# A change to a kernel

A Trainium2 kernel in Tile for eight cores. Each change is traced through the code before it is run; then its result is given, and at the end why.

## The inputs

From the reference program:

~~~python
D_MODEL = 1024
BATCH = 1
SEQ = 512
DEPTH = 2
CHUNK = 64
QBLOCK = 128
EPS = 1e-6
ADA_STD = 0.2
D_FF = 4 * D_MODEL
MIX_A = D_MODEL // 2
POOL_WINDOWS = (2, 4, 8, 16)
POOL_GROUPS = len(POOL_WINDOWS)
POOL_CH = MIX_A // POOL_GROUPS
MIX_B = D_MODEL - MIX_A
SSM_GROUP = 16
SSM_GROUPS = MIX_B // SSM_GROUP
SSM_STATE = 64
DT_MIN = 1e-3
DT_MAX = 1e-1
HEAD_DIM = 64
C_HEADS = (D_MODEL // 2) // HEAD_DIM
D_HEADS = (D_MODEL // 2) // HEAD_DIM
C_W = C_HEADS * HEAD_DIM
D_W = D_HEADS * HEAD_DIM
IDX_HEADS = 8
IDX_DIM = 64
IDX_SCALE = (IDX_HEADS ** -0.5) * (IDX_DIM ** -0.5)
TOPK_MAX = 256
IN_CD_WIDTHS = (C_W, C_W, C_W, IDX_HEADS * IDX_DIM, IDX_DIM, IDX_HEADS, D_W, D_W, D_W)
IN_CD = sum(IN_CD_WIDTHS)
N_EVEN = (DEPTH + 1) // 2
N_ODD = DEPTH // 2
kernel_name = "hybrid_pool_s5_dsa_stickbreak_trunk"
_drawn_inputs = setup_float32
def setup_float32(seed: int = 0) -> dict:
    key = jax.random.key(0)
    ks = jax.random.split(key, 26)
    f32 = jnp.float32
    nrm = lambda k, shape, s: jax.random.normal(k, shape, f32) * s
    D = D_MODEL
    G, P, C = SSM_GROUPS, SSM_STATE, SSM_GROUP
    return {
        "x": nrm(ks[0], (BATCH, SEQ, D), 1.0),
        "c": nrm(ks[1], (BATCH, D), 1.0),
        "norm_g": 1.0 + nrm(ks[2], (DEPTH, 2, D), 0.1),
        "ada_w": nrm(ks[3], (DEPTH, 2, D, 3 * D), ADA_STD * D ** -0.5),
        "ada_b": nrm(ks[4], (DEPTH, 2, 3 * D), 0.01),
        "mlp_w1": nrm(ks[5], (DEPTH, D, D_FF), D ** -0.5),
        "mlp_w2": nrm(ks[6], (DEPTH, D_FF, D), D_FF ** -0.5),
        "ab_w_in": nrm(ks[7], (N_EVEN, D, MIX_A + MIX_B), D ** -0.5),
        "ab_w_out": nrm(ks[8], (N_EVEN, MIX_A + MIX_B, D), (MIX_A + MIX_B) ** -0.5),
        "pool_w": nrm(ks[9], (N_EVEN, POOL_GROUPS, POOL_CH, POOL_CH), POOL_CH ** -0.5),
        "pool_scale": 1.0 + nrm(ks[10], (N_EVEN, MIX_A), 0.1),
        "ssm_lam_re": -0.5 + nrm(ks[11], (N_EVEN, G, P), 0.01),
        "ssm_lam_im": jnp.pi * jnp.arange(P, dtype=f32) + nrm(ks[12], (N_EVEN, G, P), 0.01),
        "ssm_log_dt": jax.random.uniform(ks[13], (N_EVEN, G), f32, math.log(DT_MIN), math.log(DT_MAX)),
        "ssm_b_re": nrm(ks[14], (N_EVEN, G, P, C), (2 * C) ** -0.5),
        "ssm_b_im": nrm(ks[15], (N_EVEN, G, P, C), (2 * C) ** -0.5),
        "ssm_c_re": nrm(ks[16], (N_EVEN, G, C, P), (2 * P) ** -0.5),
        "ssm_c_im": nrm(ks[17], (N_EVEN, G, C, P), (2 * P) ** -0.5),
        "ssm_d": nrm(ks[18], (N_EVEN, MIX_B), 1.0),
        "glu_w": nrm(ks[19], (N_EVEN, MIX_B, MIX_B), MIX_B ** -0.5),
        "glu_b": nrm(ks[20], (N_EVEN, MIX_B), 0.01),
        "cd_w_in": nrm(ks[21], (N_ODD, D, IN_CD), D ** -0.5),
        "cd_w_out": nrm(ks[22], (N_ODD, C_W + D_W, D), (C_W + D_W) ** -0.5),
        "final_g": 1.0 + nrm(ks[23], (D,), 0.1),
    }
def setup_float32(seed=0):
    import zlib
    import numpy as np
    out = dict(_drawn_inputs(seed))
    spreads = {}
    factors = {'ssm_lam_re': 64.0,
     'ssm_b_re': 3.076,
     'ssm_b_im': 3.373,
     'ssm_c_re': 3.248,
     'ssm_c_im': 3.056,
     'glu_b': 25.979}
    for name, (base, spread) in spreads.items():
        noise = np.random.default_rng([zlib.crc32(name.encode()), seed]).standard_normal(out[name].shape)
        drawn = base * np.exp(spread * noise) if base else spread * noise
        out[name] = __import__('jax').numpy.asarray(drawn.astype(out[name].dtype))
    for name, factor in factors.items():
        out[name] = (out[name] * factor).astype(out[name].dtype)
    return out
def setup_inputs():
    return {k: jnp.asarray(v).astype(jnp.bfloat16) for k, v in setup_float32(0).items()}
~~~

## The kernel

This version passes the check below. Parts that the changes do not touch are left out, as marked.

~~~python
import numpy as np
import ml_dtypes
import concourse.bass as bass
from concourse import mybir
from concourse.kernels.custom_comms.mesh import (
    tile_mesh_allgather_device,
    tile_mesh_alltoall_device,
)
G8 = [list(range(8))]
AX8 = ("core_a", "core_b", "hbm")
BF = mybir.dt.bfloat16
F32 = mybir.dt.float32
I32 = mybir.dt.int32
OP = mybir.AluOpType
AF = mybir.ActivationFunctionType
X = mybir.AxisListType.X
EPS = 1e-6
NEG = -1e30
KEEP = ('pack', 'vcol2', 'vcol1', 'pscol', 'epst', 'onet', 'one_b', 'mown', 'mall', 'mtmp', 'sall', 'shb', 'gown', 'bm0', 'bm1', 'xb0', 'xf0')
def DBG(name, ap):
    pass
def input_shard_spec():
# ... lines 23 to 39 left out
def _consts():
# ... lines 41 to 51 left out
    kk = np.tile(kk[None], (128, 1))
# ... lines 53 to 58 left out
    for r in range(8):
        kaug[r, 64] = (s // 2) * 2
        kaug[r, 65] = s % 2
        for i in range(64):
            kaug[r, i] = s == 64 * r + i
        adm[r] = np.where(s // 64 <= r, 0.0, NEG)
    qaug = np.zeros((128, 8, 64), np.float32)
    q = np.arange(64)
# ... lines 67 to 82 left out
def kernel(tc, ins, outs):
    nc = tc.nc
    V, S, T, P, SY = nc.vector, nc.scalar, nc.tensor, nc.gpsimd, nc.sync
# ... lines 86 to 94 left out
    ET = mybir.EngineType
    st = contextlib.ExitStack()
    with st:
# ... lines 98 to 102 left out
        def psum(shape=(128, 512), dt=F32):
            cnt[0] += 1
            return pp.tile(list(shape), dt, name=f"ps{cnt[0]}", tag="mm")
        cur = [None]
        def sb(shape, dt, name):
            return cur[0].tile(list(shape), dt, name=name)
        def cb(shape, dt, name):
            return cp.tile(list(shape), dt, name=name)
        def wk(shape, dt, name, bufs=2):
            return wp.tile(list(shape), dt, name=name, tag=name, bufs=bufs)
        def lt(shape, dt, name, bufs):
            cnt[0] += 1
            return cur[0].tile(list(shape), dt, name=f"{name}{cnt[0]}", tag=name, bufs=bufs)
        def gt(name, shape=(128, 8, 512)):
            cnt[0] += 1
            return wp.tile(list(shape), BF, name=f"{name}{cnt[0]}", tag="gather", bufs=4)
        def bc(ap, axis, n):
            a = ap.unsqueeze(axis)
            sh = list(a.shape)
            sh[axis] = n
            return a.to_broadcast(sh)
        AGP = "R p f -> S p R f"
# ... lines 125 to 186 left out
        def load_w1(i):
            SY.dma_start(out=w1[i][:], in_=ins["mlp_w1"][i].rearrange("(k p) f -> p k f", p=128))
        def load_w2(i):
            SY.dma_start(out=w2[i][:], in_=ins["mlp_w2"][i].rearrange("(k p) f -> p k f", p=128))
# ... lines 191 to 194 left out
        sel = pack[:, 512:576]
        seld = pack[:, 576:704]
        epst = cb([128, 1], F32, "epst")
        V.memset(epst[:], EPS)
# ... lines 199 to 221 left out
        def warm(n):
            pw_ = psum()
            for _ in range(n):
                T.matmul(pw_[:], ident, pack[:, 0:512], start=True, stop=True)
# ... lines 226 to 245 left out
        def mod_mm(m):
            pm = psum([128, 4])
            for q in range(3):
                for k in range(8):
                    T.matmul(pm[:, q : q + 1], ada[m][:, k, 128 * q : 128 * q + 128], ccol[:, k : k + 1], start=(k == 0), stop=(k == 7))
            (S.copy if m else V.tensor_copy)(mown[:, 3 * m : 3 * m + 3], pm[:, 0:3])
        def m0ag():
            tile_mesh_allgather_device(tc, m0[:], mown[:, 0:3], AGP, replica_groups=G8, stream="m0")
        def finish_mod(m):
            V.tensor_copy(shb[:, m, :], mall[:, m, 0:8])
            V.scalar_tensor_tensor(sall[:, m, :], mall[:, m, 8:16], 1.0, vcol1[:, 96 + 8 * m : 104 + 8 * m], OP.add, OP.mult)
            V.tensor_scalar(gown[:, m : m + 1], mall[:, m, bass.ds(pid + 16, 1)], 1.0, None, OP.add)
            if m:
                V.tensor_copy(sown[:, m : m + 1], sall[:, m, bass.ds(pid, 1)])
                V.tensor_tensor(gsown[:, m : m + 1], gown[:, m - 1 : m], sown[:, m : m + 1], OP.mult)
# ... lines 261 to 277 left out
        MAGIC = 12582912.0
# ... lines 279 to 305 left out
        for g2 in range(2):
            h = slice(64 * g2, 64 * g2 + 64)
            src = pct[h].rearrange("p r (a g c) -> p r a g c", g=2, c=16)[:, :, :, g2, :]
            V.tensor_copy(Cc[h], src)
        def cplx(E, dst, e0, b0, b1, neg_second, E2=None):
# ... lines 311 to 320 left out
            E = E2 or E
            yield
            for g2 in range(2):
                hh = slice(64 * g2, 64 * g2 + 64)
                o = dst[hh].rearrange("p r t (a g c) -> p r a g t c", a=2, g=2)
                E.tensor_tensor(o[:, 0, :, g2], ws[0][hh], ws[1][hh], OP.subtract)
# ... lines 327 to 372 left out
        m0ag()
        for _ in cplx(P, ABz, 0, bb[:, 0], bb[:, 1], False):
            pass
        pt1 = psum([128, 128], BF)
        T.transpose(pt1[:], vec1[:], ident)
        for g2 in range(2):
            h = slice(64 * g2, 64 * g2 + 64)
            ctv = CTm[h].rearrange("p r (a g c) -> p r a g c", g=2, c=16)[:, :, :, g2, :]
            P.tensor_copy(ctv[:, 0], Cc[h, 0])
# ... lines 382 to 412 left out
        ABT = sb([64, 16, 128], BF, "ABT")
# ... lines 414 to 437 left out
        pXt = pq2.tile([128, 2, 4, 128], F32, name="pX")
        pX = pXt[:, :, 0:2, 0:64]
        for s in range(8):
            for ri in range(2):
                for a in range(2):
                    T.matmul(pX[:, a, ri, :], ABT[32 * a : 32 * a + 32, 8 * ri + 7 - s, :], u[32 * a : 32 * a + 32, s, :], start=(s == 0), stop=True, skip_group_check=True)
        fl = "p a r j -> p (a r j)"
        def rot(o, xin, first, second, outs2):
            a_ = lt([128, 2, 2, 64], F32, "rota", 1)
            b_ = lt([128, 2, 2, 64], F32, "rotb", 1)
            V.tensor_tensor(b_[:, :, 0, :], xin[:, :, 1, :], first, OP.mult)
            V.tensor_tensor(b_[:, :, 1, :], xin[:, :, 0, :], second, OP.mult)
            V.tensor_tensor(a_[:], xin, tabc[:], OP.mult)
            if outs2 is None:
                V.tensor_tensor(o, a_[:], b_[:], OP.add)
            else:
                V.tensor_tensor(o, a_[:, :, :, 0:63].rearrange("p a r j -> p (a r) j"), b_[:, :, :, 0:63].rearrange("p a r j -> p (a r) j"), OP.add)
# ... lines 455 to 478 left out
        S.copy(pwT[:], ppw[:].rearrange("p (g c) -> p g c", g=4))
        H2 = [slice(0, 256), slice(256, 512)]
        HB = slice(64, 128)
        offv = V.value_load(offt[0:1, 0:1], min_val=0, max_val=14)
# ... lines 483 to 497 left out
        py = psum([64, 8, 64])
        for d in range(8):
            T.matmul(py[:, d:8, :], Kd[:, d, :], u[:, 0 : 8 - d, :], start=(d == 0), stop=True, skip_group_check=True)
        for m in (1, 2):
            mod_mm(m)
# ... lines 503 to 506 left out
        for t in range(8):
            for a in range(2):
                for ri in range(2):
                    T.matmul(py[32 * a : 32 * a + 32, t, :], Mz[:, ri, t, 32 * a : 32 * a + 32], Hs[:, 2 * a + ri, :], start=False, stop=True, skip_group_check=True)
        yb = sb([64, 2, 8, 32], BF, "yb")
        yall = gt("yall")[0:64]
# ... lines 513 to 519 left out
        S.activation(wcomb[0:64], wob[:], AF.Copy, scale=0.5)
        for hf in range(2):
            pwf = psum([128, 4, 128])
            for q in range(4):
                r = hf * 4 + q
                T.matmul(pwf[64:128, q, :], pwT[:, r // 2, 64 * (r % 2) : 64 * (r % 2) + 64], woas[:, r // 2, :], start=True, stop=True)
            S.copy(wcomb[64:128, 4 * hf : 4 * hf + 4, :], pwf[64:128])
        warm(4)
        tile_mesh_allgather_device(tc, mtmp[:, :, 0:6], mown[:, 3:9], AGP, replica_groups=G8, stream="m0")
# ... lines 529 to 531 left out
        def bias_row(w, c0, n, m, brow):
            pbr = psum([1, 512])
            for k in range(8):
                T.matmul(pbr[:, 0:n], shb[:, m, k : k + 1], w[:, k, c0 : c0 + n], start=(k == 0), stop=(k == 7))
            S.copy(brow[0:1, c0 : c0 + n], pbr[:, 0:n])
# ... lines 537 to 564 left out
        class Stats:
            def __init__(self):
                self.sq = wk([128, 512], BF, "sq", 1)
                self.sr = wk([1, 512], BF, "sr", 1)
                self.ps = psum([1, 512])
            def square(self, src, h):
                S.activation(self.sq[:, 256 * h : 256 * h + 256], src, AF.Square)
            def total(self, h, both=False):
                hs = slice(256 * h, 256 * h + 256)
                if both:
                    hs = slice(0, 512)
                T.matmul(self.ps[:, hs], onesd[:, 0:1], self.sq[:, hs], start=True, stop=True, skip_group_check=True)
                S.copy(self.sr[:, hs], self.ps[:, hs])
            def send(self, cc, ssr, sem):
                cc.remote_dma_broadcast_einops(ssr[:], self.sr[:], remote_sem=sem, repeat="R p f -> S (R p) f")
        def wait_x(cc, ev, ssr, sems, first=0):
            for hf in range(first, 2):
                cc.wait_inc(sems[hf], 16, acquire=[ev[:, :, 256 * hf : 256 * hf + 256]])
            cc.wait_inc(sems[2], 16, acquire=[ssr[:]])
        ev = gt("ev")
        ssr = wk([8, 512], BF, "ssr")
        with tc.collective(replica_groups=G8, shared_outs=[ev[:], ssr[:]], sems=3, stream="c") as cc:
# ... lines 587 to 591 left out
            pov = []
            for hf in range(2):
                hs = H2[hf]
                po = psum([128, 256])
                for k in range(8):
                    T.matmul(po[:], wcomb[:, k, :], comb[:, k, hs], start=(k == 0), stop=(k == 7))
                pov.append(po[:].rearrange("p (t j) -> p j t", t=8))
                V.scalar_tensor_tensor(xb[:, hs].rearrange(jt, t=8), pov[hf], gsown[:, 1:2], xTs[:, hs].rearrange(jt, t=8), OP.mult, OP.add)
                cc.remote_dma_broadcast_einops(ev[:, :, hs], xb[:, hs], remote_sem=sems[hf], repeat=AGP)
                V.scalar_tensor_tensor(xf[:, hs].rearrange(jt, t=8), pov[hf], gown[:, 0:1], xT[:, hs].rearrange(jt, t=8), OP.mult, OP.add)
                stt.square(xf[:, hs], hf)
            mod_mm(3)
            bias_row(w1[0], 256, 256, 1, bm)
            stt.total(0, both=True)
            stt.send(cc, ssr, sems[2])
            wait_x(cc, ev, ssr, sems)
        tile_mesh_allgather_device(tc, mtmp2[:], mown[:, 9:12], AGP, replica_groups=G8, stream="m0")
        xfs = cb([128, 512], F32, "xfs0")
        P.tensor_scalar(xfs[:], xf[:], sown[:, 2:3], None, OP.mult)
        V.tensor_copy(w2[0][0:1, 0, 0:1], ssr[0:1, 0:1])
        with nc.allow_non_contiguous_dma(reason="head slices"):
            load_w2(0)
            SY.dma_start(out=wc[:, :, 0:64], in_=cw[:, :, bass.ds(pid * 64 + 512, 64)])
            SY.dma_start(out=wc[:, :, 64:128], in_=cw[:, :, 2048:2112])
            SY.dma_start(out=wc[:, :, 128:192], in_=cw[:, :, bass.ds(pid * 64 + 2120, 64)])
            SY.dma_start(out=wc[:, :, 192:256], in_=cw[:, :, bass.ds(pid * 64 + 2632, 64)])
            SY.dma_start(out=wc[:, :, 256:320], in_=cw[:, :, bass.ds(pid * 64 + 1024, 64)])
            SY.dma_start(out=wc[:, :, 320:384], in_=cw[:, :, bass.ds(pid * 64 + 3144, 64)])
            SY.dma_start(out=wc[:, :, 384:896], in_=cw[:, :, 1536:2048])
            SY.dma_start(out=wc[:, :, 896:904], in_=cw[:, :, 2112:2120])
            SY.dma_start(out=admr[:], in_=d_adm[bass.ds(pid, 1), :])
        pro.close()
        cur[0] = st.enter_context(tc.sbuf_pool(name="late", bufs=1, reuse_waits="tile"))
        w1[1] = sb([128, 8, 512], BF, "w1b")
        w2[1] = sb([128, 4, 1024], BF, "w2b")
        pp2 = st.enter_context(tc.psum_pool(name="psb", bufs=2))
        def psum2(shape=(128, 512), dt=F32):
            cnt[0] += 1
            return pp2.tile(list(shape), dt, name=f"pt{cnt[0]}", tag="mm2")
        def mlp_up(i, ev, ssr, first=None):
            act = [wk([128, 4, 256], BF, f"act{h}", 1) for h in range(2)]
            stdr = wk([128, 512], BF, "stdr", 1)
            pend = []
            def flush():
                for h, f, p_ in pend:
                    T.matmul(p_[:, 0:256], bm[:, 128 * f : 128 * f + 128], stdr[:, H2[h]], start=False, stop=True, skip_group_check=bool(first) and h == 0)
                    rl = wk([128, 256], BF, "rl", 3)
                    S.activation(rl[:], p_[:, 0:256], AF.Relu)
                    V.tensor_tensor(act[h][:, f, :], rl[:], rl[:], OP.mult)
                pend.clear()
            for h in range(2):
                for f in range(4):
                    sp_ = first and h == 0
                    p_ = first[f] if sp_ else psum([128, 256])
                    for k in range(8):
                        if sp_:
                            T.matmul(p_[:, 128:256], w1[i][:, k, 128 * f : 128 * f + 128], ev[:, k, 128:256], start=False, stop=True, skip_group_check=True)
                        else:
                            T.matmul(p_[:], w1[i][:, k, 128 * f : 128 * f + 128], ev[:, k, H2[h]], start=(k == 0), stop=False)
                    pend.append((h, f, p_))
                    if h == 0 and f == (0 if first else 1):
                        pms = psum()
                        T.matmul(pms[:], ones8b[0:8, :], ssr[:], start=True, stop=True)
                        ln = wk([128, 512], F32, "ln", 1)
                        S.activation(ln[:], pms[:], AF.Ln, bias=epst[:])
                        S.activation(stdr[:], ln[:], AF.Exp, scale=0.5)
                    elif h or (f == 3 and not first):
                        flush()
            return act, ln
        PC2 = [(0, 128), (128, 256), (256, 512)]
        PC3 = [(0, 256), (256, 384), (384, 512)]
        def mlp(layer, ev, ssr):
            act, ln = mlp_up(layer, ev, ssr)
            rg = wk([128, 512], F32, "rg", 1)
            S.activation(rg[:], ln[:], AF.Exp, scale=-1.0)
            def cut(name):
                t_ = gt(name, (128, 4096))
                return [t_[:, 8 * a : 8 * b].rearrange("p (r n) -> p r n", r=8) for a, b in PC3]
            part, rv = cut("part"), cut("rv")
            with tc.collective(replica_groups=G8, shared_outs=rv, sems=3, stream="b") as cc:
                sems = cc.sems
                for pi, (a, b) in enumerate(PC3):
                    n = b - a
                    g = 512 // n
                    for i, o in enumerate(range(0, 8, g)):
                        p2 = psum2()
                        for q in range(g):
                            for f in range(4):
                                T.matmul(p2[:, n * q : n * q + n], w2[layer][:, f, 128 * (o + q) : 128 * (o + q) + 128], act[a // 256][:, f, a % 256 : a % 256 + n], start=(f == 0), stop=(f == 3))
                        src = p2[:].rearrange("p (q n) -> p q n", q=g)
                        (V.tensor_copy if i % 2 else S.copy)(part[pi][:, o : o + g, :], src)
                    cc.remote_dma_broadcast_einops(rv[pi], part[pi], remote_sem=sems[pi], rearrange="R p S f -> S p R f")
                for pi in range(3):
                    cc.wait_inc(sems[pi], 16, acquire=[rv[pi]])
            def half(pi):
                a, b = PC3[pi]
                ps = psum([128, b - a])
                for k in range(8):
                    T.matmul(ps[:], ident, rv[pi][:, k, :], start=(k == 0), stop=(k == 7))
                tm = wk([128, 256], F32, "tm")[:, 0 : b - a]
                V.tensor_tensor(tm, ps[:], rg[:, a:b], OP.mult)
                return tm
            return half
        first = []
        def x_out(half, m, xft, xfs, name, pcs, mid=None, pre=None):
            nb = wk([128, 512], BF, "nb")
            nf = wk([128, 512], F32, "nf")
            ev = gt("ev")
            ssr = wk([8, 512], BF, "ssr")
            np_ = len(pcs)
            with tc.collective(replica_groups=G8, shared_outs=[ev[:], ssr[:]], sems=np_ + 1, stream="c") as cc:
                sems = cc.sems
                stt = Stats()
                for pi, (a, b) in enumerate(pcs):
                    hs = slice(a, b)
                    tm = half(pi)
                    if pre and pi == np_ - 1:
                        V.scalar_tensor_tensor(nf[:, hs], tm, gown[:, m : m + 1], xft[:, hs], OP.mult, OP.add)
                        V.scalar_tensor_tensor(nb[:, hs], tm, gsown[:, m + 1 : m + 2], xfs[:, hs], OP.mult, OP.add)
                    else:
                        V.scalar_tensor_tensor(nb[:, hs], tm, gsown[:, m + 1 : m + 2], xfs[:, hs], OP.mult, OP.add)
                        V.scalar_tensor_tensor(nf[:, hs], tm, gown[:, m : m + 1], xft[:, hs], OP.mult, OP.add)
                    cc.remote_dma_broadcast_einops(ev[:, :, hs], nb[:, hs], remote_sem=sems[pi], repeat=AGP)
                    S.activation(stt.sq[:, hs], nf[:, hs], AF.Square)
                    if mid and pi == 0:
                        mid()
                if m == 2:
                    for _ in range(4):
                        first.append(psum([128, 256]))
                        T.matmul(first[-1][:], zrow[:, 0:128], zrow[:, 0:256], start=True, stop=True, skip_group_check=True)
                    pgb = psum2([128, 2, 128])
                    T.matmul(pgb[:], onef[:], dg[:], start=True, stop=True)
                else:
                    stt.total(0)
                if pre:
                    cc.wait_inc(sems[0], 16, acquire=[ev[:, :, pcs[0][0] : pcs[0][1]]])
                    pre(ev, 0)
                stt.total(1, both=(m == 2))
                if pre:
                    pre(ev, 1)
                stt.send(cc, ssr, sems[np_])
                if m == 2:
                    S.copy(gbc[:], pgb[:])
                for pi in range(1 if pre else 0, np_):
                    a, b = pcs[pi]
                    cc.wait_inc(sems[pi], 16, acquire=[ev[:, :, a:b]])
                cc.wait_inc(sems[np_], 16, acquire=[ssr[:]])
            return ev, ssr, nf
        V.tensor_tensor(mall[:, 3, :].rearrange("p (r q) -> p r q", q=3), mtmp2[:], vcol1[:, 72:96].rearrange("p (r q) -> p r q", q=3), OP.add)
        finish_mod(3)
        dg = sb([128, 2, 128], F32, "dg")
        V.tensor_scalar(dg[:, 0], ident, gown[:, 3:4], None, OP.mult)
        V.tensor_scalar(dg[:, 1], ident, fgo[:], None, OP.mult)
        ntri = sb([128, 128], BF, "ntri")
        P.tensor_scalar(ntri[:], tri, -NEG, None, OP.mult)
        onef = sb([128, 128], F32, "onef")
        P.memset(onef[:], 1.0)
        shm = sb([128, 8, 64], BF, "shm")
        P.tensor_tensor(shm[:], bc(shb[:, 2, :], 2, 64), bc(ones8b[:, 0:64], 1, 8), OP.mult)
        mb = sb([128, 512], BF, "mb")
        P.memset(mb[:], 0.0)
        half = mlp(0, ev, ssr)
        def mid0():
            bias_row(wc, 0, 384, 2, bcr)
        pB = psum2()
        def project_d(ev, h, k0=0, k1=8):
            if h == 0 and k0 == 0:
                T.matmul(pB[:], zrow[:, 0:128], zrow[:], start=True, stop=True, skip_group_check=True)
            for k in range(k0, k1):
                T.matmul(pB[:, H2[h]], wc[:, k, 128:256], ev[:, k, H2[h]], start=False, stop=True, skip_group_check=True)
        ev, ssr, xf = x_out(half, 1, xf, xfs, "x2", PC3, mid0, lambda e, u: project_d(e, 0, 4 * u, 4 * u + 4))
        rstd = sb([128, 512], F32, "rstd")
        stdr = sb([128, 512], BF, "stdr1")
        pA = [psum([128, 256]) for _ in range(2)]
        for h in range(2):
            for k in range(8):
                T.matmul(pA[h][:], wc[:, k, 0:128], ev[:, k, H2[h]], start=(k == 0), stop=False)
                if h == 0 and k == 4:
                    pms = psum()
                    T.matmul(pms[:], ones8b[0:8, :], ssr[:], start=True, stop=True)
        ln = wk([128, 512], F32, "ln", 1)
        own = bass.ds(pid * 64, 64)
        lno = sb([128, 64], F32, "lno")
        stdo = sb([128, 64], BF, "stdo")
        S.activation(lno[:], pms[:, own], AF.Ln, bias=epst[:])
        S.activation(stdo[:], lno[:], AF.Exp, scale=0.5)
        S.activation(ln[:], pms[:], AF.Ln, bias=epst[:])
        S.activation(stdr[:], ln[:], AF.Exp, scale=0.5)
        S.activation(rstd[:], ln[:], AF.Exp, scale=-0.5)
        xo = sb([128, 8, 64], BF, "xo")
        V.tensor_copy(xo[:], ev[:, :, own])
        V.memset(w1[1][0:1, 0, 0:1], 0.0)
        V.memset(w2[1][0:1, 0, 0:1], 0.0)
        V.memset(wc[0:1, 0, 904:905], 0.0)
        with nc.allow_non_contiguous_dma(reason="head slices"):
            SY.dma_start(out=wc[:, :, 904:1416], in_=cw[:, :, 0:512])
        load_w1(1)
        SY.dma_start(out=kaug[:], in_=d_kaug[bass.ds(pid, 1)].rearrange("o p s -> (o p) s"))
        load_w2(1)
        xfs = sb([128, 512], F32, "xfs2")
        P.tensor_scalar(xfs[:], xf[:], sown[:, 3:4], None, OP.mult)
        def own_q(pq, c0, xo, fr=(0, 4)):
            if fr[0] == 0:
                T.matmul(pq[:].rearrange("p f q -> p (f q)"), zrow[:, 0:128], zrow[:, 0:256], start=True, stop=True, skip_group_check=True)
            for f in range(*fr):
                for k in range(8):
                    T.matmul(pq[:, f, :], wc[:, k, c0 + 128 * f : c0 + 128 * f + 128], xo[:, k, :], start=False, stop=True, skip_group_check=True)
        def own_q_out(dst, pq, sc_):
            for h in range(2):
                hs = slice(64 * h, 64 * h + 64)
                S.activation(dst.rearrange("p (f h) q -> p f h q", h=2)[:, :, h, :], pq[hs], AF.Copy, scale=sc_)
        kT = sb([128, 512], BF, "kT")
        xst = sb([128, 8, 64], BF, "xst")
        V.tensor_tensor(xst[:], shm[:], bc(stdo[:], 1, 8), OP.mult)
        V.tensor_tensor(xst[:], xst[:], xo[:], OP.add)
        xom = sb([128, 8, 64], BF, "xom")
        P.tensor_tensor(xom[:], xst[:], bc(rstd[:, own], 1, 8), OP.mult)
        pqi = psum([128, 4, 64])
        own_q(pqi, 384, xst, (0, 2))
        for h in range(2):
            T.matmul(pA[h][:], bcr[:, 0:128], stdr[:, H2[h]], start=False, stop=True)
        for h in range(2):
            V.tensor_tensor(kT[:, H2[h]], pA[h][:], rstd[:, H2[h]], OP.mult)
        own_q(pqi, 384, xst, (2, 4))
        pw = psum([64, 8])
        for k in range(8):
            T.matmul(pw[:], xst[:, k, :], wc[:, k, 896:904], start=(k == 0), stop=(k == 7))
        qiT = sb([128, 8, 64], BF, "qiT")[64:128]
        own_q_out(qiT, pqi, 1.0)
        w4 = sb([128, 4], F32, "w4")
        pwv = pw[:].rearrange("p (f h) -> p f h", h=2)
        for h in range(2):
            V.tensor_copy(w4[64 * h : 64 * h + 64, :], pwv[:, :, h])
        wab = sb([128, 4], F32, "wab")
        wsg = sb([128, 4], F32, "wsg")
        V.tensor_scalar(wab[:], w4[:], -1.0, None, OP.mult)
        V.tensor_tensor(wab[:], wab[:], w4[:], OP.max)
        P.tensor_scalar(wsg[:], w4[:], 0.0, 2.0, OP.is_ge, OP.mult)
        P.tensor_scalar(wsg[:], wsg[:], -1.0, None, OP.add)
        sls = sb([128, 4, 64], BF, "sls")
        kcall = gt("kcall")[0:64]
        tile_mesh_allgather_device(tc, kcall, kT[0:64], AGP, replica_groups=G8, stream="a")
        prs, prp = [], []
        for f in range(4):
            pr_ = (psum2 if f == 1 else psum)()
            for h in range(2):
                T.matmul(pr_[64 * h : 64 * h + 64], qiT[:, 2 * f + h, :], kT[64:128], start=True, stop=True)
            prp.append(pr_)
        for f in range(4):
            P.tensor_scalar(sls[:, f, :], sel, wsg[:, f : f + 1], None, OP.mult)
        for f in range(4):
            rr = lt([128, 512], BF, "rr", 4)
            if f % 2:
                S.activation(rr[:], prp[f][:], AF.Relu, scale=wab[:, f : f + 1])
            else:
                V.tensor_scalar(rr[:], prp[f][:], wab[:, f : f + 1], 0.0, OP.mult, OP.max)
            prs.append(rr)
        psc = psum([128, 256])
        for hf in range(2):
            T.matmul(psc[64 * hf : 64 * hf + 64], one_b[:, 0:64], admr[:, 256 * hf : 256 * hf + 256], start=True, stop=False, skip_group_check=True)
        for f in range(4):
            for hf in range(2):
                T.matmul(psc[64 * hf : 64 * hf + 64], sls[:, f, :], prs[f][:, 256 * hf : 256 * hf + 256], start=False, stop=(f == 3), skip_group_check=True)
        project_d(ev, 1)
        T.matmul(pB[:], bcr[:, 128:256], stdr[:], start=False, stop=True, skip_group_check=True)
        qdT = sb([64, 512], BF, "qdT")
        kdT = sb([64, 512], BF, "kdT")
        pBs = sb([128, 512], F32, "pBs")
        S.copy(pBs[64:128], pB[64:128])
        S.activation(pBs[0:64], pB[0:64], AF.Copy, scale=0.125)
        P.tensor_tensor(kdT[:], pBs[64:128], rstd[64:128], OP.mult)
        P.tensor_tensor(qdT[:], pBs[0:64], rstd[0:64], OP.mult)
        pqc = psum([128, 4, 64])
        own_q(pqc, 904, xom)
        qcT = sb([64, 8, 64], BF, "qcT")
        prt = psum2([128, 4])
        for b in range(4):
            T.matmul(prt[:, b : b + 1], stdr[:, 128 * b : 128 * b + 128], onesd[:, 0:1], start=True, stop=True)
        rstk = sb([128, 4], F32, "rstk")
        S.activation(rstk[:], prt[:], AF.Ln, scale=8.0)
        S.activation(rstk[:], rstk[:], AF.Exp, scale=-1.0)
        vcd = sb([128, 2, 4, 64], BF, "vcd")
        pv = psum2([128, 4, 128])
        for b in range(4):
            for k in range(8):
                T.matmul(pv[:, b, :], ev[:, k, 128 * b : 128 * b + 128], wc[:, k, 256:384], start=(k == 0), stop=False)
            T.matmul(pv[:, b, :], stdr[:, 128 * b : 128 * b + 128], bcr[:, 256:384], start=False, stop=True)
        own_q_out(qcT[:], pqc, 0.125)
        vall = sb([128, 8, 256], BF, "vall")
        for b in range(4):
            S.activation(vcd[:, :, b, :], pv[:, b, :].rearrange("p (u d) -> p u d", u=2), AF.Copy, scale=rstk[:, b : b + 1])
        tile_mesh_allgather_device(tc, vall[:], vcd[:, 0].rearrange("p b d -> p (b d)"), AGP, replica_groups=G8, stream="b")
        pz = [None] * 4
        for i in range(3, -1, -1):
            n = 512 - 128 * i
            z = psum([128, n])
            T.matmul(z[:], kdT[:, 128 * i : 128 * i + 128], qdT[:, 128 * i :], start=True, stop=True, skip_group_check=True)
            T.matmul(z[:, 0:128], ident, ntri[:], start=False, stop=True, skip_group_check=True)
            pz[i] = z
        sc = sb([128, 256], F32, "sc")
        V.tensor_copy(sc[:], psc[:])
        scw = sb([128, 256], F32, "scw")
        top = sb([128, 128], F32, "top")
        for it in range(16):
            srct = sc if it == 0 else scw
            V.max(top[:, 8 * it : 8 * it + 8], srct[:])
            if it < 15:
                V.match_replace(scw[:], top[:, 8 * it : 8 * it + 8], srct[:], -3e38)
            if it == 9:
                V.memset(wcc[0:1, 0, 0:1], 0.0)
                with nc.allow_non_contiguous_dma(reason="small parameters"):
                    SY.dma_start(out=wcc[:], in_=ins["cd_w_out"][0, 0:512, :].rearrange("(h p) f -> p h f", p=128))
                    SY.dma_start(out=wcd[:], in_=ins["cd_w_out"][0, 512:1024, :].rearrange("(h p) f -> p h f", p=64))
        mg = sb([128, 128], F32, "mg")
        tb = sb([128, 128], F32, "tb")
        V.tensor_copy(tb[0:64], top[64:128, ::-1])
        V.tensor_copy(tb[64:128], top[0:64, ::-1])
        thr = sb([128, 1], F32, "thr")
        V.tensor_tensor(mg[:], top[:], tb[:], OP.max)
        V.tensor_reduce(thr[:], mg[:], X, OP.min)
        V.tensor_scalar(thr[:], thr[:], -1e29, None, OP.max)
        for hf in range(2):
            hs = slice(64 * hf, 64 * hf + 64)
            V.tensor_scalar(mb[hs, 256 * hf : 256 * hf + 256], sc[hs], thr[hs], NEG, OP.is_lt, OP.mult)
        Ls = []
        sps = {}
        def logits(f):
            L = psum()
            for h in range(2):
                T.matmul(L[64 * h : 64 * h + 64], qcT[:, 2 * f + h, :], kcall[:, 2 * f + h, :], start=True, stop=True, skip_group_check=True)
            T.matmul(L[:], kaug[:, 512 + 128 * f : 640 + 128 * f], kaug[:, 0:512], start=False, stop=True, skip_group_check=True)
            Ls.append(L)
        wts = {}
        def wt_exp(i):
            wts[i] = lt([128, 512], BF, "wt", 4)
            S.activation(wts[i][:, 0 : 512 - 128 * i], pz[i][:], AF.Exp)
        for j in range(3, -1, -1):
            n = 512 - 128 * j
            z = pz[j]
            zc = lt([128, 512], F32, "zc", 2)
            rp = sb([128, n], BF, f"rp{j}")
            sp = sb([128, n], BF, f"sp{j}")
            S.activation(zc[:, 0:n], z[:], AF.Abs)
            S.activation(zc[:, 0:n], zc[:, 0:n], AF.Exp, scale=-1.0)
            if j == 0:
                wt_exp(1)
            S.activation(sp[:], zc[:, 0:n], AF.Ln, bias=onet[:])
            S.activation(rp[:], z[:], AF.Relu)
            sps[j] = (sp, rp)
            if 0 < j < 3:
                wt_exp(j + 1)
            if j == 0:
                logits(2)
                logits(3)
            if j == 1:
                logits(0)
                logits(1)
            if j == 3:
                pbr = psum([1, 512])
                for k in range(8):
                    T.matmul(pbr[:], shb[:, 3, k : k + 1], w1[1][:, k, :], start=(k == 0), stop=(k == 7))
            for i in range(3, j - 1, -1):
                o = 128 * (i - j)
                for t_ in sps[i]:
                    T.matmul(z[:, o:], tri if i == j else nones, t_[:], start=False, stop=True, skip_group_check=True)
        wt_exp(0)
        S.copy(bm[0:1, :], pbr[:])
        mx = sb([128, 4], F32, "mx")
        sm = sb([128, 4], F32, "sm")
        PT = sb([128, 4, 4, 128], BF, "PT")
        pes = []
        def norm(f):
            V.reciprocal(sm[:, f : f + 1], sm[:, f : f + 1])
            V.tensor_scalar(pes[f][:], pes[f][:], sm[:, f : f + 1], None, OP.mult)
        for f in range(4):
            L = Ls[min(f, len(Ls) - 1)]
            if f == 0:
                warm(0)
                for e in range(4):
                    T.matmul(Ls[e][:], seld, mb[:], start=False, stop=True, skip_group_check=True)
                L = Ls[0]
                pod = psum2([64, 512])
                T.matmul(pod[:], zrow[:, 0:64], zrow[:], start=True, stop=True, skip_group_check=True)
                for i in range(3, -1, -1):
                    T.matmul(pod[:, 128 * i :], vcd[:, 1, i, :], wts[i][:, 0 : 512 - 128 * i], start=False, stop=True, skip_group_check=True)
                warm(1)
            V.tensor_reduce(mx[:, f : f + 1], L[:], X, OP.max, negate=True)
            pe = lt([128, 512], BF, "pe", 4)
            S.activation(pe[:], L[:], AF.Exp, bias=mx[:, f : f + 1], accum_out=sm[:, f : f + 1])
            pes.append(pe)
            if f == 1:
                odT = sb([64, 512], BF, "odT")
                S.copy(odT[:], pod[:])
                odall = gt("odall")[0:64]
                tile_mesh_allgather_device(tc, odall, odT[:], AGP, replica_groups=G8, stream="a")
            if f > 1:
                norm(f - 2)
        norm(2)
        norm(3)
        px = [psum([128, 256]) for _ in range(2)]
        poc = [psum([128, 2, 64]) for _ in range(2)]
        def out_d(h2, h0=0, h1=8):
            for h in range(h0, h1):
                T.matmul(px[h2][:], wcd[:, h, :], odall[:, h, H2[h2]], start=(h == 0), stop=True, skip_group_check=True)
        def pv_mm(f):
            for h in range(2):
                for b in range(4):
                    T.matmul(poc[f // 2][64 * h : 64 * h + 64, f % 2, :], vall[:, 2 * f + h, 64 * b : 64 * b + 64], PT[:, f, b, 64 * h : 64 * h + 64], start=(b == 0), stop=(b == 3), skip_group_check=True)
        ocT = sb([128, 256], BF, "ocT")
        ocall = gt("ocall", (128, 8, 256))
        ocv = ocall[:].rearrange("p r (f q) -> p f r q", f=4)
        def out_c(h, f):
            T.matmul(px[h][:].rearrange("p (r q) -> p r q", q=64), wcc[:, f, :], ocv[:, f, 4 * h : 4 * h + 4], start=False, stop=True, skip_group_check=True)
        def out1(pi):
            h = pi // 2
            if pi == 1:
                out_d(1, 4, 8)
                out_c(1, 0)
                out_c(1, 1)
            else:
                out_c(h, 2)
                out_c(h, 3)
            return px[h][:, 128 * pi : 128 * pi + 128] if pi < 2 else px[h][:]
        with tc.collective(replica_groups=G8, shared_outs=[ocall[:]], sems=2, stream="b") as cc:
            sems = cc.sems
            def send_c(g):
                gs = slice(128 * g, 128 * g + 128)
                V.tensor_copy(ocT[:, gs], poc[g][:].rearrange("p f q -> p (f q)"))
                cc.remote_dma_broadcast_einops(ocall[:, :, gs], ocT[:, gs], remote_sem=sems[g], repeat=AGP)
            for f in range(4):
                pt_ = psum2([128, 4, 128], BF)
                for b in range(4):
                    T.transpose(pt_[:, b, :], pes[f][:, 128 * b : 128 * b + 128], ident)
                (V.tensor_copy if f % 2 else S.copy)(PT[:, f], pt_[:])
                if f < 2:
                    warm((2, 1)[f])
                if f:
                    pv_mm(f - 1)
                if f == 2:
                    send_c(0)
            pv_mm(3)
            send_c(1)
            for g in range(2):
                cc.wait_inc(sems[g], 16, acquire=[ocall[:, :, 128 * g : 128 * g + 128]])
        def up_first(ev, u):
            for f in range(2 * u, 2 * u + 2):
                for k in range(8):
                    T.matmul(first[f][:, 0:128], w1[1][:, k, 128 * f : 128 * f + 128], ev[:, k, 0:128], start=False, stop=True, skip_group_check=True)
        out_d(0)
        out_c(0, 0)
        out_c(0, 1)
        out_d(1, 0, 4)
        ev, ssr, xf = x_out(out1, 2, xf, xfs, "x3", PC2, None, up_first)
        nb3 = sb([128, 512], BF, "nb3")
        P.tensor_copy(nb3[:], xf[:])
        act, ln = mlp_up(1, ev, ssr, first)
        pn = psum([128, 4, 128], BF)
        for b in range(4):
            T.transpose(pn[:, b, :], nb3[:, 128 * b : 128 * b + 128], ident)
        x3n = sb([128, 4, 128], BF, "x3n")
        V.tensor_copy(x3n[:], pn[:])
        rgl = sb([128, 2, 512], BF, "rgl")
        rgf = sb([128, 512], F32, "rgf")
        S.activation(rgf[:], ln[:], AF.Exp, scale=-1.0)
        S.copy(rgl[:, 0], rgf[:])
        prg = psum([128, 4])
        rgc = sb([128, 4], F32, "rgc")
        def rg_cols():
            for b in range(4):
                for q in range(2):
                    T.matmul(prg[:, b : b + 1], rgl[:, q, 128 * b : 128 * b + 128], onesd[:, 0:1], start=(q == 0), stop=(q == 1))
            S.activation(rgc[:], prg[:], AF.Copy, scale=8.0)
        def cut4(name):
            t_ = gt(name, (128, 4096))
            return [t_[:, 1024 * a : 1024 * a + 1024].rearrange("p (r f) -> p r f", r=8) for a in range(4)]
        part, rv, fin = cut4("part"), cut4("rv"), cut4("fin")
        sst = sb([128, 4], F32, "sst")
        ssa = [sb([128, 8, 1], F32, f"ssa{a}") for a in range(4)]
        xna = sb([128, 4, 128], BF, "xna")
        rsf = sb([128, 4], F32, "rsf")
        with tc.collective(replica_groups=G8, shared_outs=rv + fin + [t_[:] for t_ in ssa], sems=12, stream="b") as cc:
            sems = cc.sems
            def w2_half(t, fh):
                p2 = psum2()
                for f in range(4):
                    T.matmul(p2[:], act[t // 2][:, f, 128 * (t % 2) : 128 * (t % 2) + 128], w2[1][:, f, 512 * fh : 512 * fh + 512], start=(f == 0), stop=(f == 3))
                src = p2[:].rearrange("p (q n) -> p q n", q=4)
                if t == 3 and fh:
                    V.tensor_copy(part[t][:, 4:6, :], src[:, 0:2])
                    S.copy(part[t][:, 6:8, :], src[:, 2:4])
                else:
                    (S.copy if fh else V.tensor_copy)(part[t][:, 4 * fh : 4 * fh + 4, :], src)
            def send(t):
                cc.remote_dma_broadcast_einops(rv[t], part[t], remote_sem=sems[t], rearrange="R p S f -> S p R f")
            def own_sum(ts):
                pss = {}
                for t in ts:
                    cc.wait_inc(sems[t], 16, acquire=[rv[t]])
                    pss[t] = psum([128, 128])
                    for k in range(8):
                        T.matmul(pss[t][:], ident, rv[t][:, k, :], start=(k == 0), stop=(k == 7))
                tm = {t: lt([128, 128], F32, "tmf", 2) for t in ts}
                x4 = {t: lt([128, 128], F32, "x4", 2) for t in ts}
                for t in ts:
                    V.scalar_tensor_tensor(tm[t][:], pss[t][:], rgc[:, t : t + 1], gbc[:, 0], OP.mult, OP.mult)
                for t in ts:
                    V.tensor_tensor(x4[t][:], tm[t][:], x3n[:, t], OP.add)
                for t in ts:
                    V.tensor_tensor(xna[:, t], x4[t][:], gbc[:, 1], OP.mult)
                    sqj = lt([128, 128], BF, "sqj", 2)
                    S.activation(sqj[:], x4[t][:], AF.Square, scale=1.0 / 32, accum_out=sst[:, t : t + 1])
                for t in ts:
                    cc.remote_dma_broadcast_einops(fin[t], xna[:, t], remote_sem=sems[4 + t], repeat=AGP)
                    cc.remote_dma_broadcast_einops(ssa[t][:], sst[:, t : t + 1], remote_sem=sems[8 + t], repeat=AGP)
            def row_rstd(a, b):
                for t in range(a, b):
                    V.tensor_reduce(rsf[:, t : t + 1], ssa[t][:].rearrange("p r b -> p b r"), X, OP.add)
                S.activation(rsf[:, a:b], rsf[:, a:b], AF.Ln, bias=epst[:])
                S.activation(rsf[:, a:b], rsf[:, a:b], AF.Exp, scale=-0.5)
            def arrived(t):
                cc.wait_inc(sems[4 + t], 16, acquire=[fin[t]])
                cc.wait_inc(sems[8 + t], 16, acquire=[ssa[t][:]])
            def store(t):
                ob = lt([128, 1024], BF, "ob", 4)
                dst = ob[:].rearrange("p (r f) -> p r f", r=8)
                cut = 8 if t == 1 else 6
                V.tensor_scalar(dst[:, 0:cut], fin[t][:, 0:cut], rsf[:, t : t + 1], None, OP.mult)
                if cut < 8:
                    S.activation(dst[:, cut:8], fin[t][:, cut:8], AF.Copy, scale=rsf[:, t : t + 1])
                SY.dma_start(out=out[0, 128 * t : 128 * t + 128, :], in_=ob[:])
# ... lines 1122 to 1148 left out
~~~

## The check

Each version is built for the chip and then run in the instruction-level simulator with its race detector on. The run must end, and the outputs must be finite and agree with the reference within bounds. A version can fail by a data race, a semaphore race, a deadlock, NaN or inf, wrong values, a read of memory that it has not written, or a refusal by the build. The simulator fills memory that was never written with NaN and refuses most reads of bytes that still belong to an earlier tile. Tile gives a tile its slot at its first write; tiles of one tag take their slots in the order in which the code first writes them, while other ready work may be reordered; a deadlock over slots is found when the kernel is built. The race detector takes semaphore waits and drains, with what follows from them, as order. Queue order serves between TensorE's matmuls and transposes, except in the row-tile case below; on another engine it does not order a compute instruction's write after an earlier compute instruction's read, whatever the distance. It also counts as data races, when nothing orders them, two engines on one PSUM bank and 32-partition quadrant, reads included; two matmuls from different row tiles of one tiling mode into one bank and quadrant; and two Pool instructions in which different Q7 cores both read or both write the same 16 partitions, the cores being counted from each operand's start partition. A wait on an engine's compute instruction covers its earlier compute instructions. Most reads of SBUF or PSUM bytes last written under another tensor's name are refused, padding included.

## Change 1, to the kernel above

~~~diff
--- before.py
+++ after.py
@@ -748,8 +748,7 @@
         P.memset(onef[:], 1.0)
         shm = sb([128, 8, 64], BF, "shm")
         P.tensor_tensor(shm[:], bc(shb[:, 2, :], 2, 64), bc(ones8b[:, 0:64], 1, 8), OP.mult)
-        mb = sb([128, 512], BF, "mb")
-        P.memset(mb[:], 0.0)
+        mb = sb([128, 256], BF, "mb")
         half = mlp(0, ev, ssr)
         def mid0():
             bias_row(wc, 0, 384, 2, bcr)
@@ -907,12 +906,9 @@
         V.tensor_copy(tb[0:64], top[64:128, ::-1])
         V.tensor_copy(tb[64:128], top[0:64, ::-1])
         thr = sb([128, 1], F32, "thr")
-        V.tensor_tensor(mg[:], top[:], tb[:], OP.max)
+        V.scalar_tensor_tensor(mg[:], top[:], -1e29, tb[:], OP.max, OP.max)
         V.tensor_reduce(thr[:], mg[:], X, OP.min)
-        V.tensor_scalar(thr[:], thr[:], -1e29, None, OP.max)
-        for hf in range(2):
-            hs = slice(64 * hf, 64 * hf + 64)
-            V.tensor_scalar(mb[hs, 256 * hf : 256 * hf + 256], sc[hs], thr[hs], NEG, OP.is_lt, OP.mult)
+        V.tensor_scalar(mb[:], sc[:], thr[:], NEG, OP.is_lt, OP.mult)
         Ls = []
         sps = {}
         def logits(f):
@@ -968,7 +964,9 @@
             if f == 0:
                 warm(0)
                 for e in range(4):
-                    T.matmul(Ls[e][:], seld, mb[:], start=False, stop=True, skip_group_check=True)
+                    for h in range(2):
+                        hs = slice(64 * h, 64 * h + 64)
+                        T.matmul(Ls[e][:, 256 * h : 256 * h + 256], seld[hs], mb[hs], start=False, stop=True, skip_group_check=True)
                 L = Ls[0]
                 pod = psum2([64, 512])
                 T.matmul(pod[:], zrow[:, 0:64], zrow[:], start=True, stop=True, skip_group_check=True)
~~~

### Trace

1. Hunks in order.
 - Hunk 1: `mb` in the `late` pool shrinks from [128, 512] to [128, 256] BF (1024 to 512 bytes per partition). `P.memset(mb[:], 0.0)` goes.
 - Hunk 2: the clamp at -1e29 moves from its own op on `thr` into the `mg` op, now `V.scalar_tensor_tensor(mg[:], top[:], -1e29, tb[:], OP.max, OP.max)`. Two half-partition writes of `mb` become one write over 128 partitions and 256 columns.
 - Hunk 3: the mask matmul per bank `Ls[e]`, formerly K=128 over 512 columns, becomes two with K=64, at partitions `hs` = 0:64 and 64:128, into columns 0:256 and 256:512. It touches the four `Ls` PSUM banks (tag "mm"), `seld` and `mb`. No semaphore is named.

2. Hunk 1, coverage. Who writes `mb` before its first read, now that the memset is gone? `V.tensor_scalar(mb[:], sc[:], thr[:], NEG, OP.is_lt, OP.mult)` writes all 128 x 256 elements, under the name `mb`. The readers `mb[hs]` take rows 0:64 and 64:128, all 256 columns. Every byte read has been written. The first write moves from Pool to VectorE, much later; `mb` has its own name as tag, so it does not queue against a sibling tile. The space falls by 512 bytes, so no sum is needed. The removed memset's only later tie was to VectorE's write of the same tile, and that need vanishes with it.

3. Hunk 2, the clamp. Before: thr = max(min over j of max(top_j, tb_j), -1e29). After: thr = min over j of max(top_j, -1e29, tb_j). Max with a constant is monotone, so it commutes with min and the two are equal. Take a row with fewer admissible keys than the top count: its lowest entry is near -1e30. Before, the min is -1e30 and is raised to -1e29; after, that entry is raised to -1e29 and is the min. The threshold agrees.

4. Hunk 2, operands. `top`, `tb`, `mg` are F32 [128, 128] in SBUF, all at partition 0, so the two inputs start in one quadrant. The immediate -1e29 fits fp32. `thr[:]` is an F32 [128, 1] pointer scalar at partition 0, and `sc` is F32 [128, 256] at partition 0; the output is bf16 in SBUF. `scw` receives the `match_replace` results, so `sc` still holds the raw scores. The chain mg, thr, mb runs through named tiles, whose waits Tile generates. Nothing fails here.

5. Hunk 3, values. `seld` is `pack[:, 576:704]`, a 128-wide selector whose contents sit in left-out lines. Without guessing them, the algebra suffices. Old: L[m, c] += sum over k in 0..127 of seld[k, m] * mb_old[k, c], where mb_old rows 64:128 were zero in columns 0:256 and rows 0:64 were zero in columns 256:512. So columns 0:256 took only k in 0..63, and columns 256:512 only k in 64..127. New: h=0 sums k in 0..63 into 0:256 from `mb[0:64]`, h=1 sums k in 64..127 into 256:512 from `mb[64:128]`. Same sum, bar exact zeros. Both flags are start=False onto columns that `logits` has already written, so the add still holds.

6. Hunk 3, legality. Stationary `seld[hs]` is 64 x 128 and moving `mb[hs]` is 64 x 256, both bf16, starting at partition 0 or 64 together. The output is [128, 256] F32, 1024 bytes of one 2 KiB bank. Starts at 0 and 64 are allowed row positions.

7. Hunk 3, order on TensorE. Loop by hand.
 - e=0, h=0: rows 0:64, output `Ls[0][:, 0:256]`, partitions 0-127. e=0, h=1: rows 64:128, output `Ls[0][:, 256:512]`, partitions 0-127.
 - e=1 repeats this in `Ls[1]`; e=3 ends with rows 0:64 then 64:128 in `Ls[3]`.
 `Ls[e]` comes from `psum()`, [128, 512] F32, exactly one bank. Thus each pair has one shape (64 rows by 128 columns), different row tiles (0 and 64), one bank and all four quadrants. Do disjoint columns save it? The Trainium skill's page "PSUM — Partial Sum Buffer" says different row tiles cannot access one PSUM bank at the same time, that software must synchronise them, and that two such writes into one bank and quadrant raise the collision. Columns do not separate them; only bank or quadrant does.

8. Does anything order h=0 before h=1? The check accepts queue order between TensorE instructions "except across row tiles". The two write the same tile, but Tile gives two TensorE instructions queue order only. Both wait on the same `mb` producer, which is before both and orders neither against the other. No other engine's instruction lies between them: `V.tensor_reduce(mx..., L[:])` reads `Ls` only after both. Completion in program order does not close it, since matmuls in different row groups overlap in the array. So the pair is unordered.

9. Is the same shape found elsewhere, so that this reading would contradict the passing code? The `pX` loop uses row tiles 32*a, but `pXt` is [128, 2, 4, 128] F32, 2048 bytes per `a`, and `pX[:, a, ...]` puts each row tile in its own bank. `logits` writes both halves from `qcT` (partitions 0:64) and `kcall` (0:64), one row tile with two column tiles. The `pr_` matmuls both take rows 64:128. The `kaug` matmul's row count depends on an allocation in left-out lines, but it is one matmul per bank. None of these puts two row tiles of one mode into one bank, so the count agrees with the passing version.

10. Remaining neighbours. Old code had one full K=128 matmul per `Ls[e]`, which is a single row tile. After the loop, `pod` is written in a `psum2` bank of its own, with `zrow` and `vcd`; no new overlap there. `seld` is read only.

11. Weighing. Steps 2 to 6 leave the arithmetic, coverage and operands sound, so neither wrong values nor an unwritten read is expected. Steps 7 and 8 show a conflict certain on every schedule: four bank pairs, each written from row tiles 0 and 64 with no wait between. The build has no printed line that refuses it, so the forecast is that the race detector reports a PSUM data race at the first mask pair, in `Ls[0]`.

Verdict before the run: it fails with a data race (chance of passing: 5 in 100).

### Result

The version failed with a data race.

~~~text
concourse.bass_interp.WorkerRaceCondition: Worker process crashed during simulation: 1 (exit code 1), 2 (exit code 1), 3 (exit code 1), 4 (exit code 1), 5 (exit code 1), 8 (exit code 1)
Worker 1 raised bass_rust.PsumBankConflict: PSUM bank conflict (core 0): PE WRITE(ps99_1575) and the earlier PE WRITE(ps99_1575) both use PSUM bank 3, partitions 0-31, and nothing orders them: the earlier instruction is PE instruction #1478 and engine PE is only synchronized with PE instructions through #1448. PSUM collision: two Tensor Engine matmuls from different row tiles (stationary operands at SBUF partitions 0 and 64, tiling mode 64x128) write the same PSUM bank quadrant (partitions 0-127 and 0-127) without ordering. The PE array runs different row tiles of one tiling mode concurrently; [cut]
Prior Instruction I-1621 :  PE Matmult wait:S[DVE_88]>=175 out=[dt.float32@ps99_1575_set:[[512, 128], [1, 256]]] in=[dt.bfloat16@mb_898_set:[[256, 64], [1, 256]], dt.bfloat16@pack_120_set+576:[[841, 64], [1, 128]]] start_tensor_calc=False stop_tensor_calc=True tile_size=(64, 128) tile_position=(0, 0) ldweights=False  layer=timed_kernel
Current Instruction I-1622 :  PE Matmult out=[dt.float32@ps99_1575_set+256:[[512, 128], [1, 256]]] in=[dt.bfloat16@mb_898_set+16384:[[256, 64], [1, 256]], dt.bfloat16@pack_120_set+54400:[[841, 64], [1, 128]]] start_tensor_calc=False stop_tensor_calc=True tile_size=(64, 128) tile_position=(64, 0) ldweights=False  update:S[PE_88]+=2 layer=timed_kernel
Prior Instruction Traceback:
File "kernel.py", line 969, in kernel
T.matmul(Ls[e][:, 256 * h : 256 * h + 256], seld[hs], mb[hs], start=False, stop=True, skip_group_check=True)
~~~

## Trying a fix

Steps 7 and 8 found it: `ps99_1575` is `Ls[0]`, I-1621 and I-1622 are its h=0 and h=1 mask matmuls, tile (64, 128) at positions (0, 0) and (64, 0), with PE synchronised only through #1448 against #1478. The repair needs one row tile without widening `mb`.

~~~diff
--- before.py
+++ after.py
@@ -750,4 +750,9 @@
         P.tensor_tensor(shm[:], bc(shb[:, 2, :], 2, 64), bc(ones8b[:, 0:64], 1, 8), OP.mult)
         mb = sb([128, 256], BF, "mb")
+        selz = sb([128, 2, 128], BF, "selz")
+        for h in range(2):
+            hs = slice(64 * h, 64 * h + 64)
+            V.memset(selz[hs, 1 - h, :], 0.0)
+            V.tensor_copy(selz[hs, h, :], seld[hs])
         half = mlp(0, ev, ssr)
         def mid0():
@@ -966,6 +971,5 @@
                 for e in range(4):
                     for h in range(2):
-                        hs = slice(64 * h, 64 * h + 64)
-                        T.matmul(Ls[e][:, 256 * h : 256 * h + 256], seld[hs], mb[hs], start=False, stop=True, skip_group_check=True)
+                        T.matmul(Ls[e][:, 256 * h : 256 * h + 256], selz[:, h, :], mb[:], start=False, stop=True, skip_group_check=True)
                 L = Ls[0]
                 pod = psum2([64, 512])
~~~

Both mask matmuls now have 128 rows, so queue order serves. `selz[:, h]` holds `seld` on its own half and zeros on the other; finite `mb` times zero leaves the sum of step 5. Its four VectorE writes are disjoint and cover every byte. The new tile takes 512 bytes per partition, exactly what `mb` gave up, so space should hold. The remaining risk is a second fault hidden behind the first, in the clamp or in the later first write of `mb`. Chance of passing: 90 in 100.

The patched version passed the check.

The run confirms the pairing of the masks through `selz` in the simulator; the patched version was not run on a chip. The patch cures the fault. It gives up the 512 bytes saved, the 64-row operands and part of the dropped clearing: two small memsets return. "The repair needs one row tile" is too strict: a wait between the two matmuls, or separate banks, would also order or part them.

## Why change 1 failed

The deciding rule stands in the check's text and on the Trainium skill's PSUM page: queue order does not serve across row tiles, and different row tiles may not access one bank at the same time. Before the change each `Ls[e]` took its mask from one matmul over all 128 contraction rows, so there was no second row tile to order.

A run on a chip would be expected to fail too: the PSUM page measured error 1004 for such pairs at four or more fp32 columns per matmul; here there are 256. Not run on a chip.

The trace in hindsight. The forecast was right, by the real cause; steps 7 and 8 decided it.

One sentence of step 2 is false: it says that the removed memset's only later tie was to VectorE's write. The old mask matmul read `mb[:]` whole, and two of its four blocks were written by the memset alone, so the memset was tied to that read as well. Nothing rests on it, since the new matmuls read only what `V.tensor_scalar(mb[:], ...)` writes. Step 8's "Both wait" holds only as a dependence: the message shows the wait on I-1621 alone. Step 9's remark on the `kaug` matmul leaned on a left-out allocation and said so; step 5 likewise left the contents of `seld` unseen and used only algebra.

The failing run settles that the build accepts the K=64 matmuls. The patched version keeps the narrow `mb`, the moved clamp and the single `tensor_scalar`, so its pass bears out within the simulator, for all of them together, what steps 2 to 4 conclude of coverage, threshold and operands.

To carry over. When a full-height matmul is split along its contraction partitions into several that write one PSUM bank, check the row tile of each stationary operand: different row tiles of one tiling mode into one bank and quadrant need a wait or an explicit drain between them, even with disjoint columns.
